# A change to a kernel

A Trainium2 kernel in Tile. Each change is traced through the code before it is run; then its result is given, and at the end why.

## The inputs

From the reference program:

~~~python
D_MODEL = 1024
BATCH = 1
SEQ = 512
DEPTH = 2
MIX_WIDTH = D_MODEL
ATTN_HEADS = 8
ATTN_HEAD_DIM = 64
ATTN_DIM = ATTN_HEADS * ATTN_HEAD_DIM
CONV_DIM = D_MODEL // 4
CONV_WIDTH = 3
POOL_WINDOWS = (2, 4, 8, 16)
N_POOL_GROUPS = len(POOL_WINDOWS)
POOL_DIM = D_MODEL // 4
POOL_GD = POOL_DIM // N_POOL_GROUPS
D_FF = 2816
Q_BLOCK = 128
RMS_EPS = 1e-6
SPLIT_SIZES = (ATTN_DIM, ATTN_DIM, ATTN_DIM, CONV_DIM, CONV_DIM, CONV_DIM, POOL_DIM)
IN_PROJ_WIDTH = sum(SPLIT_SIZES)
SPLIT_POINTS = tuple(int(v) for v in np.cumsum(SPLIT_SIZES)[:-1])
kernel_name = "hybrid_sbattn_shortconv_pool_macaron"
_drawn_inputs = setup_inputs
def setup_inputs(seed: int = 0) -> dict:
    key = jax.random.key(seed)
    ks = jax.random.split(key, 11)
    f32 = jnp.float32
    x = jax.random.normal(ks[0], (BATCH, SEQ, D_MODEL), f32)
    norm_g = 1.0 + 0.05 * jax.random.normal(ks[1], (DEPTH, 6, D_MODEL), f32)
    ffn_w_gate = jax.random.normal(ks[2], (DEPTH, 2, D_MODEL, D_FF), f32) * D_MODEL ** -0.5
    ffn_w_up = jax.random.normal(ks[3], (DEPTH, 2, D_MODEL, D_FF), f32) * D_MODEL ** -0.5
    ffn_w_down = jax.random.normal(ks[4], (DEPTH, 2, D_FF, D_MODEL), f32) * D_FF ** -0.5
    w_in = jax.random.normal(ks[5], (DEPTH, D_MODEL, IN_PROJ_WIDTH), f32) * D_MODEL ** -0.5
    conv_w = jax.random.normal(ks[6], (DEPTH, CONV_WIDTH, CONV_DIM), f32) * CONV_WIDTH ** -0.5
    pool_w = jax.random.normal(ks[7], (DEPTH, N_POOL_GROUPS, POOL_GD, POOL_GD), f32) * POOL_GD ** -0.5
    pool_scale = 1.0 + 0.05 * jax.random.normal(ks[8], (DEPTH, POOL_DIM), f32)
    w_out = jax.random.normal(ks[9], (DEPTH, MIX_WIDTH, D_MODEL), f32) * MIX_WIDTH ** -0.5
    return {"x": x, "norm_g": norm_g, "ffn_w_gate": ffn_w_gate, "ffn_w_up": ffn_w_up,
            "ffn_w_down": ffn_w_down, "w_in": w_in, "conv_w": conv_w, "pool_w": pool_w,
            "pool_scale": pool_scale, "w_out": w_out}
def setup_inputs(seed=0):
    import zlib
    import numpy as np
    out = dict(_drawn_inputs(seed))
    spreads = {}
    factors = {}
    for name, (base, spread) in spreads.items():
        noise = np.random.default_rng([zlib.crc32(name.encode()), seed]).standard_normal(out[name].shape)
        drawn = base * np.exp(spread * noise) if base else spread * noise
        out[name] = __import__('jax').numpy.asarray(drawn.astype(out[name].dtype))
    for name, factor in factors.items():
        out[name] = (out[name] * factor).astype(out[name].dtype)
    return out
~~~

## The kernel

This version passes the check below.

~~~python
from contextlib import ExitStack
import numpy as np
import concourse.bass as bass
import concourse.tile as tile
from concourse import mybir
from concourse._compat import with_exitstack
F32 = mybir.dt.float32
F32R = mybir.dt.float32r
AF = mybir.ActivationFunctionType
ALU = mybir.AluOpType
PSUM = bass.MemoryType.PSUM
P = 128
T = 512
D = 1024
KB = D // P
DFF = 2816
FB = DFF // P
CHUNKS = (6, 8, 8)
DEPTH = 2
HALF = T // 2
WINDOWS = (2, 4, 8, 16)
PAD = 16
EPS = 1e-6
UNIT = KB * P
TAIL = 4
HEAD = 3
POOL_UNITS = (0, 2, 4, 6)
D_SUMS, D_SCORES, D_VALUES, D_LAST, D_QUERY = 8.0, 3.5, 1.5, 6.0, 3.0
C_ID, C_ONE, C_TRI, C_MASK = 0, P, 2 * P, 3 * P
C_INVW = 4 * P
C_INV16 = C_INVW + 2
C_G = C_INV16 + 2 * PAD
C_CONV = C_G + DEPTH * 6 * KB
C_PSC = C_CONV + DEPTH * 2 * 3
C_END = C_PSC + DEPTH * 2
IN_ORDER = (0, 4, 14, 16, 1, 5, 12, 18, 2, 6, 19, 15, 3, 7, 17, 13)
def _units():
    out = []
    for l in range(DEPTH):
        for half in range(2):
            k0 = 0
            for c, n in enumerate(CHUNKS):
                for j in range(k0, k0 + n):
                    out.append(("gate", l, half, j, KB))
                    out.append(("up", l, half, j, KB))
                for n0 in range(KB):
                    out.append(("down", l, half, (k0, n, n0), n))
                k0 += n
            if half == 0:
                for i in range(4):
                    out.append(("v", l, 0, i, KB))
                for j in IN_ORDER:
                    out.append(("in", l, 0, j, KB))
                for n0 in range(KB):
                    out.append(("out", l, 0, n0, KB))
    return out
UNITS = _units()
ON_POOL = {i + j for i, u in enumerate(UNITS)
           if (u[0] == "gate" and u[3] == 0) or (u[0] == "v" and u[3] == 0) for j in POOL_UNITS}
@with_exitstack
def trunk_kernel(ctx: ExitStack, tc: tile.TileContext, xt: bass.AP, wu: bass.AP,
                 consts: bass.AP, poolw: bass.AP, out: bass.AP):
    nc = tc.nc
    cpool = ctx.enter_context(tc.tile_pool(name="cpool", bufs=1))
    wpool = ctx.enter_context(tc.tile_pool(name="wpool", bufs=1))
    apool = ctx.enter_context(tc.tile_pool(name="apool", bufs=1))
    ppool = ctx.enter_context(tc.tile_pool(name="ppool", bufs=1, space=PSUM))
    RAW, HL = 2, 6
    def f32(ap):
        return ap.bitcast(F32)
    raws, ready = {}, {}
    def load(i):
        n = UNITS[i][4] * P
        t = wpool.tile([P, UNIT], F32, tag="raw", bufs=RAW, name=f"raw{i}")
        nc.sync.dma_start(out=t[:, :n], in_=wu[i, :, :n])
        raws[i] = t
    def split(i):
        n = UNITS[i][4] * P
        raw = raws.pop(i)
        h = wpool.tile([P, UNIT], F32R, tag="wh", bufs=HL, name=f"wh{i}")
        lo = wpool.tile([P, UNIT], F32R, tag="wl", bufs=HL, name=f"wl{i}")
        nc.scalar.copy(h[:, :n], raw[:, :n])
        if i in ON_POOL:
            for o in range(0, n, n // 2):
                s = slice(o, o + n // 2)
                nc.gpsimd.tensor_tensor(lo[:, s], raw[:, s], f32(h[:, s]), op=ALU.subtract)
        else:
            nc.vector.tensor_tensor(lo[:, :n], raw[:, :n], f32(h[:, :n]), op=ALU.subtract)
        ready[i] = (h, lo)
    st = {"loaded": 0, "split": 0, "used": 0}
    def ahead(n_split):
        while st["split"] < min(len(UNITS), st["used"] + n_split):
            while st["loaded"] < min(len(UNITS), st["split"] + RAW):
                load(st["loaded"])
                st["loaded"] += 1
            split(st["split"])
            st["split"] += 1
    def take():
        ahead(HL - 1)
        i = st["used"]
        st["used"] += 1
        return ready.pop(i)
    cst = cpool.tile([P, C_END], F32, name="cst")
    nc.scalar.dma_start(out=cst, in_=consts)
    pw = cpool.tile([P, DEPTH * 2 * P], F32, name="pw")
    nc.scalar.dma_start(out=pw, in_=poolw)
    ident = cst[:, C_ID:C_ID + P]
    ones = cst[:, C_ONE:C_ONE + P]
    mask = cst[:, C_MASK:C_MASK + P]
    ntri = cpool.tile([P, P], F32R, name="ntri")
    none_ = cpool.tile([P, P], F32R, name="none_")
    nc.vector.tensor_copy(ntri, cst[:, C_TRI:C_TRI + P])
    nc.vector.tensor_scalar(none_, ones, -1.0, 0.0, op0=ALU.mult, op1=ALU.add)
    expo = cpool.tile([P, 2], F32, name="expo")
    nc.vector.memset(expo, -0.5)
    def gain(l, i, c):
        o = C_G + (l * 6 + i) * KB + c
        return cst[:, o:o + 1]
    x = cpool.tile([P, KB, T], F32, name="x")
    hH = [cpool.tile([P, T], F32R, name=f"hH{c}") for c in range(KB)]
    hL = [cpool.tile([P, T], F32R, name=f"hL{c}") for c in range(KB)]
    cnt = [0]
    def uid(s):
        cnt[0] += 1
        return f"{s}_{cnt[0]}"
    def tmp(shape=(P, T), dt=F32, tag="t", bufs=5):
        return apool.tile(list(shape), dt, tag=tag, bufs=bufs, name=uid(tag))
    def bank(tag="d", bufs=3):
        return ppool.tile([P, 512], F32, tag=tag, bufs=bufs, name=uid("ps" + tag))
    line = {"now": 0.0, "last": None}
    tasks, flags, waiting = [], set(), {}
    def after(later, earlier, why):
        tc.add_manual_dep(later.ins, earlier.ins.name,
                          mybir.DependencyInfo(mybir.DependencyClass.NoSync, mybir.DependencyReason.DATA),
                          reason=why)
    def mm(dst, w, r, start, stop, us=None):
        ins = nc.tensor.matmul(dst, w, r, start=start, stop=stop, skip_group_check=True)
        if line["last"] is not None:
            after(ins, line["last"], "order")
        line["last"] = ins
        line["now"] += max(0.108, r.shape[-1] * 0.00042) if us is None else us
    def step(task):
        try:
            task[0] = line["now"] + next(task[1])
        except StopIteration:
            tasks.remove(task)
    def poll():
        while True:
            due = [t for t in tasks if t[0] <= line["now"]]
            if not due:
                return
            step(min(due, key=lambda t: t[0]))
    def side(gen, delay):
        tasks.append([line["now"] + delay, gen])
    def need(flag):
        while flag not in flags:
            step(min(tasks, key=lambda t: t[0]))
    def done(flag):
        flags.add(flag)
        for f_ in waiting.pop(flag, ()):
            f_()
    def when(flag, f_):
        if flag in flags:
            f_()
        else:
            waiting.setdefault(flag, []).append(f_)
    def mm3(dst, wH, wL, rH, rL, start, stop):
        mm(dst, wH, rH, start, False)
        mm(dst, wH, rL, False, False)
        mm(dst, wL, rH, False, stop)
    def unit(dst, w, srcH, srcL, ts, kbs=range(KB), n=KB):
        wH, wL = w
        for kb in kbs:
            s = slice(kb * P, (kb + 1) * P)
            mm3(dst[:, ts], wH[:, s], wL[:, s], srcH[kb][:, ts], srcL[kb][:, ts],
                kb == 0, kb == n - 1)
            poll()
    def unit2(dsts, ws, srcH, srcL, ts):
        for kb in range(KB):
            s = slice(kb * P, (kb + 1) * P)
            for dst, (wH, wL) in zip(dsts, ws):
                mm3(dst[:, ts], wH[:, s], wL[:, s], srcH[kb][:, ts], srcL[kb][:, ts],
                    kb == 0, kb == KB - 1)
            poll()
    def load_set(i):
        ins = nc.scalar.add_instruction(mybir.InstLoadActFuncSet(
            name=nc.get_next_instruction_name(), act_func_set_id=i, engine=mybir.EngineType.Activation))
        if last_fn:
            after(ins, last_fn[-1], "activation table")
        last_load[:] = [ins]
    last_load, last_fn = [], []
    def fn(out_, in_, f_, **kw):
        ins = nc.scalar.activation(out_, in_, f_, **kw)
        if last_load:
            after(ins, last_load[0], "activation table")
        last_fn[:] = [ins]
    HS = (slice(0, HALF), slice(HALF, T))
    ALLT = slice(0, T)
    def new_sum():
        return tmp((P, HALF), tag="ss", bufs=4)
    def add_squares(ss, src, cs, hfs, eng):
        n, ts = len(cs), slice(hfs[0] * HALF, (hfs[-1] + 1) * HALF)
        q = tmp((P, n, len(hfs) * HALF), tag="pL", bufs=4)
        nc.scalar.activation(q, src[:, cs[0]:cs[-1] + 1, ts], AF.Square)
        for j, hf in enumerate(hfs):
            for i, c in enumerate(cs):
                qq = q[:, i, j * HALF:(j + 1) * HALF]
                if c == 0:
                    eng.tensor_copy(ss[hf], qq)
                else:
                    eng.tensor_tensor(ss[hf], ss[hf], qq, op=ALU.add)
    def rstd(ss, factor):
        ps = bank("s", 1)
        for b in range(2):
            mm(ps[:, b:b + 1], ss[:, b * P:(b + 1) * P], ones[:, 0:1], True, True, 0.22)
        ms = tmp((P, 2), tag="ms", bufs=4)
        nc.vector.tensor_scalar(ms, ps[:, 0:2], 1.0 / D, EPS, op0=ALU.mult, op1=ALU.add)
        r = tmp((P, 2), tag="r", bufs=4)
        nc.gpsimd.tensor_tensor(r, ms, expo, op=ALU.pow)
        dg = tmp((P, HALF), tag="pH", bufs=4)
        for b in range(2):
            nc.vector.tensor_scalar(dg[:, b * P:(b + 1) * P], ident, r[:, b:b + 1], factor,
                                    op0=ALU.mult, op1=ALU.mult)
        yield 2.2
        rb = bank("s", 1)
        mm(rb[:, :HALF], ones, dg, True, True, 0.43)
        return r, rb[:, :HALF]
    def prenorm_blocks(l, gi, c, hf, ss):
        ts = HS[hf]
        for k in (c, c + 1):
            g = gain(l, gi, k)
            nc.scalar.activation(hH[k][:, ts], x[:, k, ts], AF.Identity, scale=g)
            nc.vector.scalar_tensor_tensor(hL[k][:, ts], x[:, k, ts], g, f32(hH[k][:, ts]),
                                           op0=ALU.mult, op1=ALU.subtract)
        add_squares({hf: ss}, x, (c, c + 1), (hf,), nc.gpsimd if c < KB - 2 else nc.vector)
    def pre_rstd(key, ss, hf, rbs, rs):
        rs[hf], rb = yield from rstd(ss, 1.0)
        nc.vector.tensor_copy(rbs[:, HS[hf]], rb)
        done((key, "r", hf))
    def boundary(key, l, post, pre, factor, f, fss, hf, rbs, rs):
        ts = HS[hf]
        _, rb = yield from rstd(fss[hf], factor)
        ss = new_sum() if pre is not None else None
        for c in range(0, KB, 2):
            t = tmp((P, 2, HALF), tag="pH", bufs=4)
            for k in range(2):
                nc.vector.scalar_tensor_tensor(t[:, k, :], f[:, c + k, ts], gain(l, post, c + k), rb,
                                               op0=ALU.mult, op1=ALU.mult)
            if pre is not None:
                nc.vector.tensor_tensor(x[:, c:c + 2, ts], x[:, c:c + 2, ts], t, op=ALU.add)
                prenorm_blocks(pre[0], pre[1], c, hf, ss)
            else:
                eng = nc.vector if c % 4 else nc.gpsimd
                eng.tensor_tensor(x[:, c:c + 2, ts], x[:, c:c + 2, ts], t, op=ALU.add)
                nc.sync.dma_start(out=out[:, c:c + 2, ts], in_=x[:, c:c + 2, ts])
        done((key, "h", hf))
        if pre is not None:
            yield 9.5
            yield from pre_rstd(key, ss, hf, rbs, rs)
    def new_rbs():
        return tmp((P, T), tag="rb", bufs=2)
    def ffn(key, rbs, finish):
        f = apool.tile([P, KB, T], F32, tag="f", bufs=1, name=uid("f"))
        def evac(pg, pu, ts, hid):
            n = ts.stop - ts.start
            g = tmp()
            u = tmp()
            nc.vector.tensor_tensor(g[:, :n], pg[:, ts], rbs[:, ts], op=ALU.mult)
            nc.vector.tensor_tensor(u[:, :n], pu[:, ts], rbs[:, ts], op=ALU.mult)
            fn(g[:, :n], g[:, :n], AF.Silu)
            nc.vector.tensor_tensor(u[:, :n], g[:, :n], u[:, :n], op=ALU.mult)
            nc.scalar.copy(hid[0][:, ts], u[:, :n])
            nc.gpsimd.tensor_tensor(hid[1][:, ts], u[:, :n], f32(hid[0][:, ts]), op=ALU.subtract)
        def new_hid():
            return (apool.tile([P, T], F32R, tag="hidH", bufs=8, name=uid("hidH")),
                    apool.tile([P, T], F32R, tag="hidL", bufs=8, name=uid("hidL")))
        for c, n in enumerate(CHUNKS):
            hid = [new_hid() for _ in range(n)]
            j = 0
            if c == 0:
                ws = [(take(), take()) for _ in range(HEAD)]
                for hf in range(2):
                    need((key, "h", hf))
                    for (wg, wup), hd in zip(ws, hid):
                        pg, pu = bank("z", 4), bank("z", 4)
                        unit2((pg, pu), (wg, wup), hH, hL, HS[hf])
                        when((key, "r", hf), lambda a=(pg, pu, HS[hf], hd): evac(*a))
                    need((key, "r", hf))
                j = HEAD
            while j < n:
                wg, wup = take(), take()
                pg, pu = bank("z", 4), bank("z", 4)
                unit(pg, wg, hH, hL, ALLT)
                unit(pu, wup, hH, hL, ALLT)
                evac(pg, pu, ALLT, hid[j])
                j += 1
            hidH = [h[0] for h in hid]
            hidL = [h[1] for h in hid]
            last = c == len(CHUNKS) - 1
            def store(n0, ps, ts):
                if c == 0:
                    nc.scalar.copy(f[:, n0, ts], ps[:, ts])
                else:
                    nc.vector.tensor_tensor(f[:, n0, ts], f[:, n0, ts], ps[:, ts], op=ALU.add)
            if last:
                return project_out(f, hidH, hidL, n, store, finish)
            dense_out(range(KB), hidH, hidL, n, store)
    def dense_out(n0s, srcH, srcL, n, store, early=2, flag=None):
        first = []
        for i, n0 in enumerate(n0s):
            w = take()
            ps = bank()
            if i < early:
                unit(ps, w, srcH, srcL, ALLT, range(n - 1), n)
                first.append((n0, w, ps))
                if i < early - 1:
                    continue
                if flag is not None:
                    need(flag)
                for n0, w, ps in first:
                    unit(ps, w, srcH, srcL, ALLT, (n - 1,), n)
                    store(n0, ps, ALLT)
            else:
                unit(ps, w, srcH, srcL, ALLT, range(n), n)
                store(n0, ps, ALLT)
    def project_out(f, srcH, srcL, n, store, finish, **kw):
        fss = [new_sum() for _ in range(2)]
        def keep(n0, ps, ts):
            store(n0, ps, ts)
            add_squares(fss, f, (n0,), (0, 1), nc.gpsimd)
        dense_out(range(KB - TAIL), srcH, srcL, n, keep, **kw)
        ws = [take() for _ in range(TAIL)]
        for hf in range(2):
            for i in range(TAIL):
                n0 = KB - TAIL + i
                ps = bank()
                unit(ps, ws[i], srcH, srcL, HS[hf], range(n), n)
                store(n0, ps, HS[hf])
                add_squares(fss, f, (n0,), (hf,), nc.gpsimd if i < TAIL - 2 else nc.vector)
            side(finish(f, fss, hf), 2.0)
    def to_parts(dstH, dstL, src):
        nc.scalar.copy(dstH, src)
        nc.vector.tensor_tensor(dstL, src, f32(dstH), op=ALU.subtract)
    LAY = {(0, 0): (0, 0, 0, 256), (1, 0): (0, 256, 128, 128),
           (0, 1): (1, 0, 256, 256), (1, 1): (1, 256, 256, 256),
           (2, 1): (2, 0, 256, 256), (3, 1): (2, 256, 384, 128)}
    WIDTH = (384, 512, 384)
    TILES = (0, 2, 1)
    class Head:
        def __init__(self, qk, vs, p, e, mix):
            self.qk, self.vs, self.p, self.mix = qk, vs, p, mix
            self.rows = slice(e * 64, e * 64 + 64)
            self.z, self.sp, self.a = {}, {}, {}
        def scores(self):
            qH, qL, kH, kL = self.qk
            for ti in TILES:
                z = self.z[ti] = bank("z", 4)
                first = True
                for (kb, _), (tt, col, q0, n) in LAY.items():
                    if tt != ti:
                        continue
                    ks = slice(kb * P, (kb + 1) * P)
                    qs = slice(q0, q0 + n)
                    for i, (kk, qq) in enumerate(((kH, qH), (kH, qL), (kL, qH))):
                        mm(z[:, col:col + n], kk[self.rows, ks], qq[self.rows, qs], first, i == 2)
                        first = False
                n = WIDTH[ti]
                t = tmp()
                nc.scalar.activation(t[:, :n], z[:, :n], AF.Abs)
                fn(t[:, :n], t[:, :n], AF.Exp, scale=-1.0)
                fn(t[:, :n], t[:, :n], AF.Ln, bias=1.0)
                nc.vector.scalar_tensor_tensor(t[:, :n], z[:, :n], 0.0, t[:, :n],
                                               op0=ALU.max, op1=ALU.add)
                if ti != 1:
                    for col in (0, 256):
                        nc.vector.tensor_tensor(t[:, col:col + P], t[:, col:col + P], mask, op=ALU.mult)
                self.sp[ti] = self.parts(t, n)
        def parts(self, t, n):
            hi = tmp(dt=F32R, tag="pH", bufs=4)
            lo = tmp(dt=F32R, tag="pL", bufs=4)
            to_parts(hi[:, :n], lo[:, :n], t[:, :n])
            return hi, lo
        def sums(self):
            for ti in TILES:
                z = self.z[ti]
                for (kb, qh), (tt, col, q0, n) in LAY.items():
                    if tt != ti:
                        continue
                    todo = [(ntri, tt, col, col, n)]
                    for (k2, qh2), (t2, col2, q2, n2) in LAY.items():
                        if qh2 == qh and k2 > kb:
                            todo.append((none_, t2, col2, col + q2 - q0, n2))
                    for m, t2, c2, o, n2 in todo:
                        for part in self.sp[t2]:
                            mm(z[:, o:o + n2], m, part[:, c2:c2 + n2], False, True)
                n = WIDTH[ti]
                t = tmp()
                fn(t[:, :n], z[:, :n], AF.Exp)
                if ti != 1:
                    for col in (0, 256):
                        nc.vector.scalar_tensor_tensor(t[:, col:col + P], t[:, col:col + P], 2.0, mask,
                                                       op0=ALU.min, op1=ALU.mult)
                self.a[ti] = self.parts(t, n)
        def values(self):
            o = bank("z", 4)
            first = True
            ps = slice(self.p * P, (self.p + 1) * P)
            for (kb, _), (ti, col, q0, n) in LAY.items():
                vH, vL = self.vs[kb]
                aH, aL = self.a[ti]
                for vv, aa in ((vH, aH), (vL, aH), (vH, aL)):
                    mm(o[:, q0:q0 + n], vv[:, ps], aa[:, col:col + n], first, True)
                    first = False
            to_parts(self.mix[0][self.rows, :], self.mix[1][self.rows, :], o[self.rows, :])
    def mixer(key, l, rbs, finish, rs):
        mix = [(apool.tile([P, T], F32R, tag="hidH", bufs=8, name=uid("mixH")),
                apool.tile([P, T], F32R, tag="hidL", bufs=8, name=uid("mixL"))) for _ in range(KB)]
        vs = []
        vv = apool.tile([P, 8, T], F32R, tag="f", bufs=1, name=uid("v"))
        def values(wv, tb):
            ps = bank("z", 4)
            ts = slice(tb * P, (tb + 1) * P)
            for kb in range(KB):
                wH, wL = wv[kb // 2]
                cs = slice((kb % 2) * 512, (kb % 2) * 512 + 512)
                for i, (hh, ww) in enumerate(((hH, wH), (hH, wL), (hL, wH))):
                    mm(ps, hh[kb][:, ts], ww[:, cs], kb == 0 and i == 0, kb == KB - 1 and i == 2)
                poll()
            vs.append((vv[:, 2 * tb, :], vv[:, 2 * tb + 1, :]))
            def evac():
                vH, vL = vs[tb]
                r = rs[tb // 2][:, tb % 2:tb % 2 + 1]
                nc.scalar.activation(vH, ps, AF.Identity, scale=r)
                nc.vector.scalar_tensor_tensor(vL, ps, r, f32(vH), op0=ALU.mult, op1=ALU.subtract)
            when((key, "r", tb // 2), evac)
        def project():
            w = take()
            ps = bank()
            unit(ps, w, hH, hL, ALLT)
            return ps
        def query_out(p, factor, ps):
            t = tmp()
            nc.vector.scalar_tensor_tensor(t, ps, factor, rbs, op0=ALU.mult, op1=ALU.mult)
            a = tmp(dt=F32R, tag="qk", bufs=4)
            b = tmp(dt=F32R, tag="qk", bufs=4)
            to_parts(a, b, t)
            qk.setdefault(p, []).extend((a, b))
            ready[p] = line["now"] + D_QUERY
        def query(p, factor):
            query_out(p, factor, project())
        def conv_c(b):
            ps = project()
            cv[b] = tmp(tag="c", bufs=2)
            nc.vector.tensor_tensor(cv[b], ps, rbs, op=ALU.mult)
        def conv_h(b):
            ps = project()
            u = cv[b]
            t = tmp()
            nc.vector.tensor_tensor(t, ps, rbs, op=ALU.mult)
            nc.gpsimd.tensor_tensor(u, u, t, op=ALU.mult)
            o = C_CONV + (l * 2 + b) * 3
            y = cv[b] = tmp(tag="c", bufs=2)
            nc.vector.tensor_scalar(y, u, cst[:, o + 2:o + 3], None, op0=ALU.mult)
            for i in (1, 2):
                nc.vector.scalar_tensor_tensor(y[:, i:], u[:, :T - i], cst[:, o + 2 - i:o + 3 - i], y[:, i:],
                                               op0=ALU.mult, op1=ALU.add)
        def conv_b(b):
            ps = project()
            t = tmp()
            nc.vector.tensor_tensor(t, ps, rbs, op=ALU.mult)
            nc.gpsimd.tensor_tensor(t, t, cv[b], op=ALU.mult)
            to_parts(*mix[4 + b], t)
        def pool(b):
            ps = project()
            p_ = tmp(tag="c", bufs=2)
            nc.vector.tensor_tensor(p_, ps, rbs, op=ALU.mult)
            w0, w1 = WINDOWS[2 * b], WINDOWS[2 * b + 1]
            s = p_
            w = 1
            while w < w1:
                rows = slice(0, P) if 2 * w <= w0 else slice(64, P)
                s2 = tmp()
                if 2 * w > w0:
                    nc.gpsimd.tensor_copy(s2[0:64, :], s[0:64, :])
                nc.gpsimd.tensor_copy(s2[rows, :w], s[rows, :w])
                nc.gpsimd.tensor_tensor(s2[rows, w:], s[rows, w:], s[rows, :T - w], op=ALU.add)
                s = s2
                w *= 2
            d = pd[b] = tmp(tag="c", bufs=2)
            nc.vector.scalar_tensor_tensor(d, s, cst[:, C_INVW + b:C_INVW + b + 1], p_,
                                           op0=ALU.mult, op1=ALU.subtract)
            i16 = cst[:, C_INV16 + b * PAD:C_INV16 + (b + 1) * PAD]
            nc.vector.tensor_tensor(d[:, :PAD], s[:, :PAD], i16, op=ALU.mult)
            nc.vector.tensor_tensor(d[:, :PAD], d[:, :PAD], p_[:, :PAD], op=ALU.subtract)
        def pool_map(b):
            ps = bank()
            o = (l * 2 + b) * P
            mm(ps, pw[:, o:o + P], pd[b], True, True, 0.86)
            sc = cst[:, C_PSC + l * 2 + b:C_PSC + l * 2 + b + 1]
            mH, mL = mix[6 + b]
            nc.scalar.activation(mH, ps, AF.Identity, scale=sc)
            nc.vector.scalar_tensor_tensor(mL, ps, sc, f32(mH), op0=ALU.mult, op1=ALU.subtract)
        qk, cv, pd, ready = {}, {}, {}, {}
        def attention():
            prev = None
            for h in range(8):
                head = Head(qk[h // 2], vs, h // 2, h % 2, mix[h // 2])
                head.scores()
                done((key, "scores", h))
                gap = D_SUMS
                if prev is not None:
                    yield D_VALUES
                    prev.values()
                    gap -= D_VALUES + 1.6
                yield gap
                head.sums()
                if h < 7:
                    yield D_SCORES
                    if h % 2:
                        p = (h + 1) // 2
                        while p not in qk or len(qk[p]) < 4:
                            yield 1.0
                        yield ready[p] - line["now"]
                prev = head
            yield D_LAST
            prev.values()
            done((key, "mix"))
        wv = [take() for _ in range(4)]
        wq = [take() for _ in range(2)]
        pq = [bank() for _ in range(2)]
        for hf in range(2):
            need((key, "h", hf))
            values(wv, 2 * hf)
            values(wv, 2 * hf + 1)
            for w, ps in zip(wq, pq):
                unit(ps, w, hH, hL, HS[hf])
            need((key, "r", hf))
        query_out(0, 0.125, pq[0])
        query_out(0, 1.0, pq[1])
        load_set(6)
        side(attention(), D_QUERY)
        work = [
            lambda: conv_c(0), lambda: conv_h(0),
            lambda: query(1, 0.125), lambda: query(1, 1.0),
            lambda: conv_b(0), lambda: pool(0),
            lambda: query(2, 0.125), lambda: query(2, 1.0),
            lambda: (pool_map(0), pool(1)), lambda: conv_c(1),
            lambda: query(3, 0.125), lambda: query(3, 1.0),
            lambda: conv_h(1), lambda: (pool_map(1), conv_b(1)),
        ]
        for w in work:
            w()
        blocks = (4, 5, 6, 7, 0, 1, 2, 3)
        f = apool.tile([P, KB, T], F32, tag="f", bufs=1, name=uid("m"))
        def store(n0, ps, ts):
            nc.vector.tensor_copy(f[:, n0, ts], ps[:, ts])
        project_out(f, [mix[i][0] for i in blocks], [mix[i][1] for i in blocks], KB, store, finish,
                    early=3, flag=(key, "mix"))
        load_set(18)
    for hf in range(2):
        for c in range(0, KB, 2):
            nc.scalar.dma_start(out=x[:, c:c + 2, HS[hf]], in_=xt[:, c:c + 2, HS[hf]])
    rbs = new_rbs()
    rs = {}
    for hf in range(2):
        ss = new_sum()
        for c in range(0, KB, 2):
            prenorm_blocks(0, 0, c, hf, ss)
        done((0, "h", hf))
        side(pre_rstd(0, ss, hf, rbs, rs), 5.0 * (hf + 1))
    norms = [(l, i) for l in range(DEPTH) for i in (0, 2, 4)]
    for n, (l, i) in enumerate(norms):
        nrbs, nrs = new_rbs(), {}
        pre = norms[n + 1] if n + 1 < len(norms) else None
        def finish(f, fss, hf):
            return boundary(n + 1, l, i + 1, pre, 1.0 if i == 2 else 0.5, f, fss, hf, nrbs, nrs)
        if i == 2:
            mixer(n, l, rbs, finish, rs)
        else:
            ffn(n, rbs, finish)
        rbs, rs = nrbs, nrs
    while tasks:
        step(min(tasks, key=lambda t: t[0]))
def _tiles(w):
    k, n = w.shape
    return w.reshape(k // P, P, n // P, P).transpose(2, 1, 0, 3).reshape(n // P, P, (k // P) * P)
def _pack_units(ffn_w_gate, ffn_w_up, ffn_w_down, w_in, w_out):
    wu = np.zeros((len(UNITS), P, UNIT), np.float32)
    col = np.concatenate([np.asarray([4, 5, 6, 7, 0, 1, 2, 3])])
    gates = {(l, h): _tiles(ffn_w_gate[l, h]) for l in range(DEPTH) for h in range(2)}
    ups = {(l, h): _tiles(ffn_w_up[l, h]) for l in range(DEPTH) for h in range(2)}
    ins = {l: _tiles(w_in[l]) for l in range(DEPTH)}
    outs = {l: _tiles(w_out[l].reshape(KB, P, D)[col].reshape(D, D)) for l in range(DEPTH)}
    for i, (kind, l, half, j, n) in enumerate(UNITS):
        if kind == "gate":
            wu[i] = gates[l, half][j]
        elif kind == "up":
            wu[i] = ups[l, half][j]
        elif kind == "down":
            k0, nk, n0 = j
            w = ffn_w_down[l, half][k0 * P:(k0 + nk) * P, n0 * P:(n0 + 1) * P]
            wu[i, :, :nk * P] = w.reshape(nk, P, P).transpose(1, 0, 2).reshape(P, nk * P)
        elif kind == "in":
            wu[i] = ins[l][j]
        elif kind == "v":
            w = w_in[l][j * 2 * P:(j + 1) * 2 * P, D:D + 512]
            wu[i] = w.reshape(2, P, 512).transpose(1, 0, 2).reshape(P, 1024)
        elif kind == "out":
            wu[i] = outs[l][j]
    return wu
def _pack_consts(norm_g, conv_w, pool_scale):
    c = np.zeros((P, C_END), np.float32)
    i = np.arange(P)
    c[:, C_ID:C_ID + P] = np.eye(P)
    c[:, C_ONE:C_ONE + P] = 1.0
    c[:, C_TRI:C_TRI + P] = np.where(i[:, None] >= i[None, :], -1.0, 0.0)
    c[:, C_MASK:C_MASK + P] = np.where(i[:, None] < i[None, :], 1.0, 0.0)
    for b in range(2):
        for g in range(2):
            w = WINDOWS[2 * b + g]
            rows = slice(g * 64, g * 64 + 64)
            c[rows, C_INVW + b] = 1.0 / w
            c[rows, C_INV16 + b * PAD:C_INV16 + (b + 1) * PAD] = 1.0 / np.minimum(np.arange(1, PAD + 1), w)
    c[:, C_G:C_G + DEPTH * 6 * KB] = norm_g.reshape(DEPTH * 6 * KB, P).T
    c[:, C_CONV:C_CONV + DEPTH * 6] = conv_w.reshape(DEPTH, 3, 2, P).transpose(3, 0, 2, 1).reshape(P, DEPTH * 6)
    c[:, C_PSC:C_PSC + DEPTH * 2] = pool_scale.reshape(DEPTH * 2, P).T
    return c
def _pack_poolw(pool_w):
    w = np.zeros((P, DEPTH, 2, P), np.float32)
    for l in range(DEPTH):
        for g in range(4):
            r = (g % 2) * 64
            w[r:r + 64, l, g // 2, r:r + 64] = pool_w[l, g]
    return w.reshape(P, DEPTH * 2 * P)
def kernel(x, norm_g, ffn_w_gate, ffn_w_up, ffn_w_down, w_in, conv_w, pool_w, pool_scale, w_out):
    import concourse.bacc as _bacc
    from concourse.bass_utils import run_bass_kernel_spmd as _run
    arrays = {
        "in_xt_dram": np.ascontiguousarray(np.asarray(x)[0].reshape(T, KB, P).transpose(2, 1, 0)),
        "in_w_dram": _pack_units(*(np.asarray(w) for w in (ffn_w_gate, ffn_w_up, ffn_w_down, w_in, w_out))),
        "in_consts_dram": _pack_consts(np.asarray(norm_g), np.asarray(conv_w), np.asarray(pool_scale)),
        "in_poolw_dram": _pack_poolw(np.asarray(pool_w)),
    }
    nc = _bacc.Bacc("TRN2", target_bir_lowering=False, num_devices=1)
    args = [nc.dram_tensor(n, a.shape, F32, kind="ExternalInput").ap() for n, a in arrays.items()]
    args.append(nc.dram_tensor("out_0_dram", (P, KB, T), F32, kind="ExternalOutput").ap())
    with tile.TileContext(nc) as tc:
        trunk_kernel(tc, *args)
    r = _run(nc, [arrays], core_ids=[0])
    got = np.asarray(r.results[0]["out_0_dram"])
    return np.ascontiguousarray(got.transpose(2, 1, 0)).reshape(1, T, D)
~~~

## The check

Each version is built for the chip and then run in the instruction-level simulator with its race detector on. The run must end, and the outputs must be finite and agree with the reference within bounds. A version can fail by a data race, a semaphore race, a deadlock, NaN or inf, wrong values, a read of memory that it has not written, or a refusal by the build. The simulator fills memory that was never written with NaN and refuses most reads of bytes that still belong to an earlier tile. Tile gives a tile its slot at its first write; tiles of one tag take their slots in the order in which the code first writes them, while other ready work may be reordered; a deadlock over slots is found when the kernel is built.

## Change 1, to the kernel above

~~~diff
--- before.py
+++ after.py
@@ -22,7 +22,7 @@
 PAD = 16
 EPS = 1e-6
 UNIT = KB * P
-TAIL = 4
+TAIL = 6
 HEAD = 3
 POOL_UNITS = (0, 2, 4, 6)
 D_SUMS, D_SCORES, D_VALUES, D_LAST, D_QUERY = 8.0, 3.5, 1.5, 6.0, 3.0
@@ -222,9 +222,9 @@
             nc.vector.tensor_scalar(dg[:, b * P:(b + 1) * P], ident, r[:, b:b + 1], factor,
                                     op0=ALU.mult, op1=ALU.mult)
         yield 2.2
-        rb = bank("s", 1)
-        mm(rb[:, :HALF], ones, dg, True, True, 0.43)
-        return r, rb[:, :HALF]
+        ps = bank("s", 1)
+        mm(ps[:, :HALF], ones, dg, True, True, 0.43)
+        return r, ps[:, :HALF]
     def prenorm_blocks(l, gi, c, hf, ss):
         ts = HS[hf]
         for k in (c, c + 1):
@@ -239,7 +239,9 @@
         done((key, "r", hf))
     def boundary(key, l, post, pre, factor, f, fss, hf, rbs, rs):
         ts = HS[hf]
-        _, rb = yield from rstd(fss[hf], factor)
+        _, ps = yield from rstd(fss[hf], factor)
+        rb = tmp((P, HALF), tag="rbf", bufs=2)
+        nc.scalar.copy(rb, ps)
         ss = new_sum() if pre is not None else None
         for c in range(0, KB, 2):
             t = tmp((P, 2, HALF), tag="pH", bufs=4)
~~~

### Trace

1. Hunks, in order.
- `TAIL = 4` becomes 6. This alters `range(KB - TAIL)` (4 blocks to 2), the number of `take()` calls held in `ws`, and the index `n0 = KB - TAIL + i`.
- In `rstd`, `rb` is renamed `ps`; same PSUM tag "s", same matmul, same returned slice.
- In `boundary`, `rstd`'s PSUM result is copied by `nc.scalar.copy(rb, ps)` into a new SBUF tile, tag "rbf", [128, 256] fp32, 2 slots.

2. Rename in `rstd`. Could the second `ps` disturb the first? The first is read by `nc.vector.tensor_scalar(ms, ps[:, 0:2], ...)` before `yield 2.2`. The later name is bound to a new tile, and `pre_rstd` still receives a slice of it. Only a name changes.

3. New copy. ScalarE may read PSUM and write SBUF, by the Trainium skill's PSUM page. The `ones` by `dg` matmul writes all 256 columns before the copy reads them. Every later `rb` in `boundary` is the SBUF tile, of the same [128, 256] shape, written in full. Tag "rbf" has two slots, and the two halves use one each. This closes.

4. Space, in bytes per partition.
- wpool: 8192 + 24576 + 24576 = 57344.
- cpool: cst 658 floats, padded 2656; pw 2048; ntri and none_ 1024; expo 32; x, hH, hL 49152; sum 54912.
- apool: t 10240, ss 4096, pL 8192, pH 8192, ms and r 256, rb 4096, f 16384, hidH and hidL 32768, qk 8192, c 4096; sum 96512.
- Before: 208768. With rbf 2048: 210816. The SBUF page gives about 208 KiB usable, 212992. It fits by about 2,000.

5. Weight slots with six tail units. Let the tail begin at unit u. The first `take()` splits through u+4, the second through u+5; these fill the six slots of "wh" and "wl". Takes three to six ask for u+6 to u+9, which must wait for u to be released. Does the tail need any of those? It reads only u to u+5, all resident, and frees u after its second half. Splits are written in unit order, so the waiting ones do not stand before what the tail needs. No cycle is found here.

6. `dense_out` in the FFN: `n0s = range(2)`, `early=2`. At i=0, `if i < early - 1: continue` is taken. At i=1 it is not; the loop over `first` finishes blocks 0 and 1 with kb = n-1, and `store` runs for both. `keep` squares c=0, so `if c == 0: eng.tensor_copy(ss[hf], qq)` starts both sums. The tail does n0 = 2 to 7. FFN output is complete.

7. `dense_out` in the mixer: `early=3, flag=(key, "mix")`, `n0s = range(2)`. At i=0: 0 < 2, `continue`. At i=1: 1 < 2, `continue`. There is no i=2. The loop ends, so `need(flag)` never runs, the kb=7 term of blocks 0 and 1 is never issued, and `store` is never called for n0 = 0 and 1. With the former range(4), i=2 reached that code.

8. Consequence for the sums. `fss = [new_sum() for _ in range(2)]` only allocates. `keep` was to square c=0; it is never called. The first tail trip is hf=0, i=0, n0=2: `add_squares(fss, f, (2,), (0,), nc.gpsimd)`. c is 2, so the branch is `eng.tensor_tensor(ss[hf], ss[hf], qq, op=ALU.add)`. It reads `ss[0]` before any write to that tile. Could another line have written it? `fss` is local to `project_out`, and `finish` only reads it in `rstd`. The read is of bytes never written in this tile, in a slot used earlier by other "ss" tiles.

9. Further faults of the same cause. `f[:, 0, :]` and `f[:, 1, :]` are never written in the mixer's `f`, yet `boundary` reads `f[:, c + k, ts]` from c=0. Without `need(flag)`, the tail's kb=7 matmuls read mix[3] with no line ensuring that heads 6 and 7 have been emitted; whether `poll()` gets there in time depends on the modelled clock.

10. Weighing. The first FFN is sound. The first mixer then reads an unwritten sum on every schedule, and later unwritten blocks of `f`. NaN or wrong values would be what follows if the read were let through, but the unwritten read is met first. A build stop over a tile read before its first write is a lesser possibility. The forecast is a read of memory not written for this tile, at layer 0's mixer projection.

Verdict before the run: it reads memory that it has not written, or goes out of bounds (chance of passing: 2 in 100).

### Result

The version read memory that it had not written, or went out of bounds.

~~~text
RuntimeError: Attempt to read data for sbuf tensor ss_512_4822 (id: 671) accessed memory that's potentially conflicting with
  - ss_184_2449 (line 127, id: 334)
~~~

## Trying a fix

Steps 7 and 8 found this: `ss_512_4822` is a mixer sum that `add_squares` reads unwritten, over bytes last held by `ss_184_2449`. `TAIL = 6` leaves two blocks against `early=3`. The repair must finish every block passed; capping `early` in `dense_out` serves each caller.

~~~diff
--- before.py
+++ after.py
@@ -309,4 +309,5 @@
             dense_out(range(KB), hidH, hidL, n, store)
     def dense_out(n0s, srcH, srcL, n, store, early=2, flag=None):
+        early = min(early, len(n0s))
         first = []
         for i, n0 in enumerate(n0s):
~~~

The mixer now has `early` 2, so at i=1 it runs `need(flag)`, issues kb=7 for both blocks and stores them; `keep` then starts both sums. The FFN calls are unchanged. Two "d" banks are held instead of three. The remaining risk is the six weight units held by the tail and the changed order of the side tasks, but the mixer's `wv` and `wq` already hold six. A pass is likely. Chance of passing: 88 in 100.

The patched version passed the check.

The run confirms that the fault is gone with `TAIL = 6` and the "rbf" copy kept; the patched version was not run on a chip. The patch cures it and gives up no part of the change; only two blocks, not three, can be begun before `need(flag)`. Another place is `early=3` in the mixer's `project_out` call. The try's "is a mixer sum" is a reading from the code: the message names no layer.

## Why change 1 failed

The deciding rule is the check's own: most reads of bytes that still belong to an earlier tile are refused, this one among them. Before the change, the mixer's four blocks gave `dense_out` a trip 2, which waited for the flag, finished all three deferred blocks and called `keep` for block 0, so each sum was written before anything was added to it.

A chip would be harmed (not run): by the code it would add onto stale sums and read blocks of `f` that the mixer never wrote.

The trace in hindsight. Step 7 decided it, by running both trips of the mixer's `dense_out` against `early=3`; step 8 carried it to the unwritten sum. Recounted: 658 constants, 54912 + 96512 + 57344 = 208768, with rbf 210816, under about 208 KiB by about 2,000; six takes split through u+9.

The patched version keeps `TAIL = 6` and the "rbf" copy and passes, so for the build and simulator it bears out steps 3 to 5 taken together: no space refusal and no slot deadlock. The faults of step 9 are absent there. Two remarks were guesses: whether `poll()` would emit heads 6 and 7 in time, and the "lesser possibility" of a build stop. The message does not show the layer.

To carry over. When a change shortens a loop whose deferred work is flushed at a fixed trip, run every caller's trip count against that trip and see that the flush, its flag wait and the first write of each accumulator still happen.
